# A change to a kernel

A Trainium2 kernel in raw Bass. Each change is traced through the code before it is run; then its result is given, and at the end why.

## The inputs

From the reference program:

~~~python
D_MODEL = 1024
BATCH = 1
SEQ = 256
DEPTH = 2
ATT_HEADS = 8
ATT_QK_DIM = 64
ATT_V_DIM = 2 * ATT_QK_DIM
ATT_QK_WIDTH = ATT_HEADS * 2 * ATT_QK_DIM
ATT_WIDTH = ATT_HEADS * ATT_V_DIM
Q_BLOCK = 128
ROPE_THETA = 10000.0
LAMBDA_STD = 0.1
CONV_WIDTH = D_MODEL
CONV_TAPS = 31
CONV_LN_EPS = 1e-5
RWKV_WIDTH = D_MODEL
RWKV_HEAD_DIM = 64
RWKV_HEADS = RWKV_WIDTH // RWKV_HEAD_DIM
DECAY_LORA = 64
AAA_LORA = 64
GATE_LORA = 128
RWKV_GN_EPS = 64e-5
ATT_IN = 2 * ATT_QK_WIDTH + ATT_WIDTH
CONV_IN = 2 * CONV_WIDTH
RWKV_IN = 3 * RWKV_WIDTH + DECAY_LORA + AAA_LORA + GATE_LORA
N_BRANCH = 3
GATE_IN = N_BRANCH * D_MODEL
C_IN = ATT_IN + CONV_IN + RWKV_IN + GATE_IN
PEER_HEADS = 8
PEER_TOPK = 16
N_KEYS = 128
N_EXPERTS = N_KEYS * N_KEYS
PEER_QUERY_DIM = 256
PEER_HALF = PEER_QUERY_DIM // 2
PEER_CHUNK = 128
NORM_EPS = 1e-6
MAX_POS_OFFSET = 4096
kernel_name = "hybrid_gated_diffattn_conformer_rwkv7_peer"
~~~

The reference program's inputs, by name, type and shape:

~~~text
x: float32 [1, 256, 1024]
c: float32 [1, 1024]
positions: int32 [1, 256]
w_ada: float32 [2, 1024, 6144]
b_ada: float32 [2, 6144]
norm1_g: float32 [2, 1024]
w_in: float32 [2, 1024, 11520]
lam_q1: float32 [2, 64]
lam_k1: float32 [2, 64]
lam_q2: float32 [2, 64]
lam_k2: float32 [2, 64]
att_head_g: float32 [2, 8, 128]
w_att_o: float32 [2, 1024, 1024]
conv_w: float32 [2, 31, 1024]
conv_b: float32 [2, 1024]
conv_ln_g: float32 [2, 1024]
conv_ln_b: float32 [2, 1024]
w_conv_o: float32 [2, 1024, 1024]
rwkv_mu: float32 [2, 3328]
rwkv_w0: float32 [2, 1024]
rwkv_w2: float32 [2, 64, 1024]
rwkv_a0: float32 [2, 1024]
rwkv_a2: float32 [2, 64, 1024]
rwkv_g2: float32 [2, 128, 1024]
rwkv_k_k: float32 [2, 1024]
rwkv_k_a: float32 [2, 1024]
rwkv_r_k: float32 [2, 16, 64]
rwkv_gn_g: float32 [2, 1024]
rwkv_gn_b: float32 [2, 1024]
w_rwkv_o: float32 [2, 1024, 1024]
w_out: float32 [2, 1024, 1024]
norm2_g: float32 [2, 1024]
peer_w_q: float32 [2, 1024, 2048]
peer_key1: float32 [2, 128, 128]
peer_key2: float32 [2, 128, 128]
peer_u: float32 [2, 16384, 1024]
peer_v: float32 [2, 16384, 1024]
final_g: float32 [1024]
~~~

## The kernel

This version passes the check below. Parts that the changes do not touch are left out, as marked.

~~~python
from contextlib import ExitStack
import concourse.bass as bass
from concourse import mybir
import numpy as np
P = 128
T = 256
D = 1024
KD = D // P
TT = T // P
DEPTH = 2
H = 8
RH = 16
HN = 64
TAPS = 31
KEYS = 128
EPS = 1e-6
LN_EPS = 1e-5
GN_EPS = 64e-5
DECAY = float(np.exp(-0.5))
N_ADA, N_GATE, N_O = 2 * D // T, 12, 4
GATES_IN_ATT, GATES_LATE = 6, 4
ADA = 0
# ... lines 23 to 36 stand in the diff
PAIRS = CHUNKS // 2
# ... lines 38 to 45 stand in the diff
                  ("ln_g", 8), ("ln_b", 8), ("mu", 26), ("w0", 8), ("a0", 8), ("k_k", 8), ("k_a", 8), ("r_k", 8),
                  ("gn_g", 8), ("gn_b", 8), ("lam", 256), ("lam_init", 2), ("keys", 256)):
    PRM[_name] = (_n, _n + _w)
    _n += _w
N_PRM = _n
CST = {}
_n = 0
for _name, _w in (("ident", 128), ("ones", 128), ("head_ones", 128), ("pair_mask", 512), ("merge_mask", 3 * 128), ("block_mask", 8),
                  ("causal", 256), ("iota", 128), ("scan_keep", 256), ("inv_freq", 1), ("eps", 3)):
# ... lines 55 to 70 left out
def gate_steps(c):
    for tt in range(TT):
# ... lines 73 to 105 left out
class Chain:
    def __init__(self, eng, sem):
        self.eng, self.sem, self.n = eng, sem, 0
    def join(self, ins):
        self.sent(ins)
        self.settle()
    def sent(self, ins):
        self.n += 1
        ins.then_inc(self.sem, 1)
    def settle(self):
        self.eng.wait_ge(self.sem, self.n)
def build(nc, stream, prm_dram, cst_dram, pos_dram, c_dram, fg_dram, x_dram, out_dram):
# ... lines 118 to 120 left out
    with ExitStack() as ctx:
# ... lines 122 to 128 left out
        ring = sb("ring", [P, SLOTS, BLK])
# ... lines 130 to 140 left out
        small = sb("small", [P, 256])
        route = sb("route", [P, 3, T])
        ps = ctx.enter_context(nc.psum_tensor("ps", [P, 8, 512], F32))
        def K(name):
            return cst[:, CST[name][0]:CST[name][1]]
        def V(name, i=None):
            a, b = PRM[name]
            return prm[:, a:b] if i is None else prm[:, a + i:a + i + 1]
        def view(off, *shape):
            n = int(np.prod(shape))
            ap = R[:, off:off + n]
            if len(shape) == 1:
                return ap
            names = "abcd"[:len(shape)]
            return ap.rearrange(f"p ({' '.join(names)}) -> p {' '.join(names)}", **{k: s for k, s in zip(names, shape)})
# ... lines 156 to 158 left out
        def hot_part(off, *shape):
            flat = hot[:, :, :, :].rearrange("p a b c -> p (a b c)")[:, off:off + int(np.prod(shape))]
            names = "abcd"[:len(shape)]
            return flat.rearrange(f"p ({' '.join(names)}) -> p {' '.join(names)}", **{k: s for k, s in zip(names, shape)})
        ident, ones, head_ones = K("ident"), K("ones"), K("head_ones")
        blk = [ring[:, s, :].rearrange("p (k m) -> p k m", k=KD) for s in range(SLOTS)]
        eps = [cst[:, CST["eps"][0] + i:CST["eps"][0] + i + 1] for i in range(3)]
        gates = view(0, 24, T)
        merged = view(6144, KD, T)
        rw = view(8192, 26, T)
        qk = view(14848, 8, 2, T)
        vtok = view(18944, TT, D)
        upad = view(20992, KD, T + TAPS - 1)
        cy = view(23280, KD, T)
        zraw = view(25328, 2, 2, T + 1)
        glu = view(26356, 2, T)
        ropet = view(26868, 2, 2, 2, T)
        sc = view(25328, 4, T)
# ... lines 177 to 185 stand in the diff
        kkT = view(0, KD, T)
        bonus, yT = view(0, KD, T), view(2048, KD, T)
        rv = view(8192 + 4096, KD, T)
        vt = view(8192, TT, D)
        bt = view(8192 + 2048, D)
        kt = view(8192 + 3072, D)
        Gm = ((view(14848, 4, 4, P), view(16896, 4, 4, P)),
              (view(12288, 4, 4, P), hot_part(0, 4, 4, P)))
        pre = (hot_part(0, HALF_MATS, P), view(2048, HALF_MATS, P))
# ... lines 195 to 201 left out
        rhs_u = hT[:, 4:6, :].rearrange("p a (b c) -> p (a b) c", c=HN)[:, 0:8, :]
        uu = hT[:, 6:8, :].rearrange("p a (b c) -> p (a b) c", c=HN)[:, 0:8, :]
        smid = view(32256, 4, HN)
# ... lines 205 to 208 left out
        cand = view(8704, TT, 16, 16)
        cwk = view(9216, TT, 16, 16)
        tv = view(9728, 2 * TT * H, 16)
        ti = view(10240, 2 * TT * H, 16)
        tif = view(10752, 2 * TT * H, 16)
        top = view(11264, TT * H, 16)
        seli = view(11520, TT * H, 16)
        ab = view(11776, 2, T)
        abf = view(12288, 2, T)
        i12 = view(12800, TT, 3, P)
# ... lines 219 to 227 left out
        u_hi, u_lo = peer("u_hi", 16384, U_DEEP, D), peer("u_lo", 19456, U_DEEP, D)
        h_hi, h_lo = peer("h_hi", 22528, KD, T), peer("h_lo", 24576, KD, T)
        act_s = view(26624, 4, T)
        v_hi, v_lo = peer("v_hi", 0, V_DEEP, D), peer("v_lo", 4096, V_DEEP, D)
        c_row, a_row = view(8192, ROWS_DEEP, T), view(9216, ROWS_DEEP, T)
        w_hi, w_lo = over(hot_at, "w_hi", 512, 2, T), over(hot_at, "w_lo", 1024, 2, T)
        gates_dram = nc.dram_tensor("gate_rows", (KEYS, P, T), F32, kind="Internal").ap()
        diag_dram = nc.dram_tensor("diag_blocks", (2, P // SUB, HALF_MATS, SUB, SUB), F32, kind="Internal").ap()
# ... lines 236 to 242 stand in the diff
        stag = sb("stag", [P, 2, 3, 16])
        zero = sb("zero", [P, P])
        landed = [sem(f"block_landed{s}") for s in range(SLOTS)]
        used = sem("block_used")
        ada_used = sem("late_ada_used")
        lora_used = sem("lora_used")
        bank_read = [sem(f"bank_read{b}") for b in range(4)]
# ... lines 250 to 252 left out
        names = ("squares", "sumsq", "root", "h_ready", "ada_sum", "zraw_read", "glu_ready", "rope_added", "scores",
                 "scores_read", "masked", "probs", "maps", "maps_T", "maps_T_copied", "att_out", "att_out_copied", "att_root", "att_recip", "att_sums", "att_normed", "ln_mm", "ln_root",
                 "lora_mm", "lora_read", "tok_T", "tok_T_copied", "pairs_mm", "pairs_masked", "z1_mm", "z1_copied", "ct_ready",
                 "dxy_mm", "dxy_added", "pre_mm", "pre_copied", "small_done", "expanded", "rhs_mm", "rhs_copied", "u_mm", "u_copied", "y_mm", "y_copied", "s_mm", "s_copied",
                 "key_mm", "key_read", "route_T", "route_copied", "hot_ready", "gates_mm", "gates_copied", "s_ready", "s_gelu",
                 "acc_ready", "red_mm", "kk_squares", "kk_sums", "kk_root", "kk_recip", "kk_spread", "bonus_mm", "pre_ready", "ar_ready", "gn_mm", "gn_root", "zeroed", "lam_sum", "lam_exp", "att_squares", "conv_act", "lora_act",
                 "gn_squares", "ln_squares", "bonus_prod", "rwkv_out", "merged_ready", "normed", "ln_affine", "decay_sums",
                 "decays", "centred", "top_shifted", "top_exp", "route_ready", "staged", "c_silu", "zh_hi", "zh_split", "kk_unit",
                 "zw_hi", "zw_lo", "half_stored", "rest_stored", "u_hi",
                 "u_lo", "v_hi", "v_lo", "w_raw", "w_hi", "w_split", "mixed", "h_split")
        S = {n: sem(n) for n in names}
# ... lines 264 to 268 left out
        diag_in = sem("diag_landed")
        small_out = sem("small_stored")
        small_in = sem("small_landed")
        act_out = [sem(f"act_stored{i}") for i in range(4)]
        cleared = [c_in, *diag_out, diag_in, small_out, small_in, ada_used, lora_used, *row_in, *act_out, *landed, used, *bank_read, pe_ch, act_ch, dve_ch, pool_ch, prm_in, stage, *S.values()]
        block = ctx.enter_context(nc.Block())
# ... lines 275 to 282 stand in the diff
                return MIX_O - Z + 2 * N_O + GATES_LATE + (n - OUT) // 2
            return MIX_O - Z + 4 * N_O + GATES_LATE + n - W_Q
        def taken(n):
            return n + 1 - sum(m <= n for m in ADA_LATE + (LORA,))
        def bank(n):
            return gi(n) % 4
        def bank_wait(eng, n):
            if gi(n) // 4:
                eng.wait_ge(bank_read[bank(n)], gi(n) // 4)
        def was_read(eng, n):
            eng.wait_ge(bank_read[bank(n)], gi(n) // 4 + 1)
        def pair(n):
            return ps[:, bank(n), :].rearrange("p (a t) -> p a t", a=2)
        def gate_tiles(n):
            i = n - Z_GATE if n < MIX_O else N_GATE - GATES_LATE + n - LATE_GATE
            return gates[:, 2 * i:2 * i + 2, :]
        def gate_block(u):
            return Z_GATE + u - 1 if 1 <= u <= GATES_IN_ATT else None
        def own_half(b):
            def one(s):
                return ps[:, b, s * P + s % 2 * HN:s * P + s % 2 * HN + HN]
            return bass.AP(one(0).tensor, one(0).offset, [one(0).ap[0], [2 * P, 2], [P + HN, 2], [1, HN]])
        class Stages:
            def __init__(self, eng):
                self.eng, self.k = eng, 0
            def meet(self):
                self.k += 1
                self.eng.drain().then_inc(stage, 1)
                self.eng.wait_ge(stage, 4 * self.k)
# ... lines 312 to 324 left out
        def _(sp):
            sp.dma_start(cst[:, :], cst_dram).then_inc(cst_in, 16)
            sp.dma_start(small[:, :].bitcast(I32), pos_dram).then_inc(cst_in, 16)
            sp.dma_start(fg[:, :], fg_dram).then_inc(cst_in, 16)
            sp.dma_start(xT[:, :, :], x_dram).then_inc(cst_in, 16)
            with sp.Fori(0, DEPTH) as l:
                sp.dma_start(prm[:, :], prm_dram[l]).then_inc(prm_in, 16)
                sp.dma_start(c_row1, c_dram).then_inc(c_in, 16)
                for n in range(SLOTS):
                    sp.dma_start(ring[:, n, :], stream[l * BLOCKS + n]).then_inc(landed[n], 16)
                with sp.Fori(1, MIX_O // SLOTS) as g:
                    for j in range(SLOTS):
                        sp.wait_ge(used, g * SLOTS + (j - SLOTS + 1))
                        sp.dma_start(ring[:, j, :], stream[l * BLOCKS + g * SLOTS + j]).then_inc(landed[j], 16)
                def emptied(n):
                    if n in ADA_LATE:
                        sp.wait_ge(ada_used, ADA_LATE.index(n) + 1)
                    elif n == LORA:
                        sp.wait_ge(lora_used, 1)
                    else:
                        sp.wait_ge(used, taken(n))
                def load(n):
                    sp.dma_start(ring[:, n % SLOTS, :], stream[l * BLOCKS + n]).then_inc(landed[n % SLOTS], 16)
# ... lines 348 to 357 left out
                for n in range(MIX_O // SLOTS * SLOTS, RELAY):
                    if n == MIX_O + 2:
                        sp.wait_ge(S["att_squares"], 1)
                        sp.dma_start(c_row2, c_dram).then_inc(c_in, 16)
# ... lines 362 to 380 left out
                sp.dma_start(c_row2, c_dram).then_inc(c_in, 16)
# ... lines 382 to 413 left out
        def _(pe):
            mm = nc.tensor.matmul
            def arrived(n):
                pe.wait_ge(landed[n % SLOTS], 16 * (n // SLOTS + 1))
            def project(n, src, token_major=False):
                arrived(n)
                bank_wait(pe, n)
                w, o = blk[n % SLOTS], pair(n)
                for a in range(2):
                    for k in range(KD):
                        if token_major:
                            ins = mm(o[:, a, :], src[:, k, a * P:(a + 1) * P], w[:, k, :], start=k == 0, stop=k == KD - 1)
                        else:
                            ins = mm(o[:, a, :], w[:, k, a * P:(a + 1) * P], src[:, k, :], start=k == 0, stop=k == KD - 1)
                ins.then_inc(used, 1)
            def project_split(n, token_major=False):
                pe.wait_ge(S["zw_lo"], n - Z + 1)
                bank_wait(pe, n)
                o, wh, wl = pair(n), zw_hi[:, (n - Z) % 3], zw_lo[:, n % SLOTS]
                for a in range(2):
                    cols = slice(a * P, (a + 1) * P)
# ... lines 435 to 440 left out
                ins.then_inc(used, 1)
# ... lines 442 to 451 left out
            with pe.Fori(0, DEPTH) as l:
                st = Stages(pe)
# ... lines 454 to 459 left out
                for u in range(8):
# ... lines 461 to 473 left out
                    for j in range(2):
                        for kt_ in range(tt + 1):
                            ins = nc.tensor.transpose(ps[:, 6 + j, T + kt_ * P:T + (kt_ + 1) * P],
                                                      at[:, j, kt_ * P:(kt_ + 1) * P], ident)
                    ins.then_inc(S["maps_T"], 1)
                    pe.wait_ge(S["maps_T_copied"], u + 1)
                    for j in range(2):
                        h = 2 * b + j
                        for kt_ in range(tt + 1):
                            ins = mm(ps[:, 4, T + j * P:T + (j + 1) * P], vtok[:, kt_, h * P:(h + 1) * P], atT[:, j, kt_, :],
                                     start=kt_ == 0, stop=kt_ == tt)
                    ins.then_inc(S["att_out"], 1)
                st.meet()
                total_sum(cy, 0)
                pe.wait_ge(S["att_squares"], 1)
                for h in range(H):
                    for tt in range(TT):
                        i = tt * H + h
                        ins = mm(ps[:, 4, i:i + 1], sqw[:, h, tt * P:(tt + 1) * P], ones[:, 0:1], start=True, stop=True)
                ins.then_inc(S["att_sums"], 1)
                project(MIX_O - 2, hT)
                pe.wait_ge(S["ln_squares"], 1)
                total_sum(csq, 1)
                pe.wait_ge(S["att_recip"], 1)
                for h in range(H):
                    for tt in range(TT):
                        i = tt * H + h
                        ins = mm(ps[:, 4 + h // 2, h % 2 * T + tt * P:h % 2 * T + (tt + 1) * P],
                                 small[:, 128 + i:129 + i].broadcast_to([P, P]), ident, start=True, stop=True)
# ... lines 503 to 553 stand in the diff
                for i in range(2 * HALF_MATS):
                    tt, p = i % 4 // 2, i // GRP * 2 + i % 2
                    hb = HN * (i // 4 % 2)
                    rows, toks = slice(hb, hb + HN), slice(tt * P, (tt + 1) * P)
                    if i >= HALF_MATS and i % 4 == 0:
                        pe.wait_ge(S["pre_copied"], i // 4 - 3)
# ... lines 560 to 565 stand in the diff
                for u in range(8):
                    if u >= 2:
                        pe.wait_ge(S["tok_T_copied"], u - 1)
                    src = rv if u < 4 else (Bh if u < 6 else Kh)
                    for q in range(4):
                        if u < 4:
                            tt, m = u // 2, (u % 2) * 4 + q
                        else:
                            tt, m = 0, (u % 2) * 4 + q
                        ins = nc.tensor.transpose(ps[:, 4 + u % 2, q * P:(q + 1) * P], src[:, m, tt * P:(tt + 1) * P], ident)
                    ins.then_inc(S["tok_T"], 1)
                project(LATE_GATE + 3, hT)
                pe.wait_ge(S["tok_T_copied"], 8)
                was_read(pe, LATE_GATE + 2)
                was_read(pe, LATE_GATE + 3)
                def pairs(g, *which):
                    for s in which if g < 4 else ():
                        tt, h = s // 4, 4 * g + s % 4
                        hb, p = HN * (h % 2), h // 2
                        rows, toks = slice(hb, hb + HN), slice(tt * P, (tt + 1) * P)
                        if g * GRP + s >= 4:
                            pe.wait_ge(S["pairs_masked"], g * GRP + s - 3)
                        rhs = AR[rows, p, tt, :, :].rearrange("p a b -> p (a b)")
                        mm(ps[:, s % 4, 0:T], Bh[rows, p, toks], rhs, start=True, stop=True)
                        mm(ps[:, s % 4, T:2 * T], Kh[rows, p, toks], rhs, start=True, stop=True).then_inc(S["pairs_mm"], 1)
                def gn_sums(g, src, b):
                    for a in range(2):
                        ins = mm(ps[:, b, a * T:(a + 1) * T], head_ones, src[:, a, :], start=True, stop=True)
# ... lines 594 to 747 left out
        def _(act):
            A = nc.scalar.activation
            def norm_root(count):
                A(sqx, xT[:, :, :], ACT.Square).then_inc(S["squares"], 1)
                act.wait_ge(S["sumsq"], count)
                A(rstd[:, :], ps[:, 4, 0:T], ACT.Sqrt, bias=eps[0], scale=1.0 / D).then_inc(S["root"], 1)
# ... lines 754 to 757 left out
            with act.Fori(0, DEPTH) as l:
                st, ch = Stages(act), Chain(act, act_ch)
# ... lines 760 to 763 left out
                A(small[:, 102:104], small[:, 100:102], ACT.Exp).then_inc(S["lam_exp"], 1)
                def block_hi(n):
# ... lines 766 to 768 left out
                    if n >= Z + 3:
                        act.wait_ge(used, n - 2)
                    A(zw_hi[:, (n - Z) % 3], blk[n % SLOTS], ACT.Copy).then_inc(S["zw_hi"], 1)
# ... lines 772 to 776 left out
                for n in range(Z, Z_GATE):
                    if not Z_QK <= n < Z_V:
                        act.wait_ge(used, n + 1)
                    if n < Z_RWKV:
# ... lines 781 to 783 left out
                        A(glu[:, i % 2, :], pair(n)[:, 1, :], ACT.Sigmoid).then_inc(S["glu_ready"], 1)
                    elif n < Z_QK:
# ... lines 786 to 788 left out
                        A(zraw[:, i % 2, :, 1:T + 1], pair(n), ACT.Copy).then_inc(bank_read[bank(n)], 1)
                    elif n >= Z_V:
                        i = n - Z_V
                        A(vtok[:, :, i * T:(i + 1) * T], pair(n), ACT.Copy).then_inc(bank_read[bank(n)], 1)
                    block_hi(n + 3)
                st.meet()
                def gate(n):
                    act.wait_ge(used, taken(n))
                    A(gate_tiles(n), pair(n), ACT.Sigmoid).then_inc(bank_read[bank(n)], 1)
                for u in range(8):
# ... lines 799 to 801 left out
                    for g4 in range(4):
                        ins = A(sc[:, g4, 0:nk], sc[:, g4, 0:nk], ACT.Exp, bias=small[:, g4:g4 + 1],
                                accum_out=small[:, 8 + g4:9 + g4])
# ... lines 805 to 810 left out
                    A(atT[:, :, 0:tt + 1, :], ps[:, 6:8, T:].rearrange("p j (k q) -> p j k q", k=2)[:, :, 0:tt + 1, :],
                      ACT.Copy).then_inc(S["maps_T_copied"], 1)
                    act.wait_ge(S["att_out"], u + 1)
                    A(ao[:, 2 * b:2 * b + 2, tt * P:(tt + 1) * P],
                      ps[:, 4, T:].rearrange("p (j q) -> p j q", j=2), ACT.Copy).then_inc(S["att_out_copied"], 1)
                st.meet()
# ... lines 817 to 852 stand in the diff
                for i in range(8):
                    act.wait_ge(S["pre_mm"], i + 1)
                    A(pre[i // 4][:, i % 4 * 4:i % 4 * 4 + 4, :], ps[:, i % 4, :].rearrange("p (s q) -> p s q", s=4), ACT.Copy)\
                        .then_inc(S["pre_copied"], 1)
                gate(LATE_GATE + 2)
                for u in range(8):
# ... lines 859 to 863 left out
                    A(dst, ps[:, 4 + u % 2, :], ACT.Copy).then_inc(S["tok_T_copied"], 1)
                gate(LATE_GATE + 3)
                def gn_square(g):
# ... lines 867 to 871 left out
                    A(gn_sq[g], yT[:, 2 * g:2 * g + 2, :], ACT.Square).then_inc(S["gn_squares"], 1)
                def gn_sqrt(g):
                    act.wait_ge(S["gn_mm"], 2 * g + 2)
                    A(gn_sq[g], ps[:, 5, :].rearrange("p (a t) -> p a t", a=2), ACT.Sqrt, bias=eps[2], scale=1.0 / HN).then_inc(S["gn_root"], 1)
                for g in range(4):
                    for lev in range(LEVELS):
                        for half in range(2):
                            act.wait_ge(S["z1_mm"], (g * LEVELS + lev) * 2 + half + 1)
                            A(Z1[:, half * 4:half * 4 + 4, :], ps[:, 4 + half, :].rearrange("p (s q) -> p s q", s=4), ACT.Copy)\
                                .then_inc(S["z1_copied"], 1)
                    for tt in range(TT):
# ... lines 883 to 886 left out
                        A(rhs_u[:, 0:4, :].rearrange("p (j a) i -> p j a i", a=2), own_half(6), ACT.Copy).then_inc(S["rhs_copied"], 1)
                        act.wait_ge(S["u_mm"], e + 1)
                        A(uu[:, 0:4, :].rearrange("p (j a) i -> p j a i", a=2), own_half(7), ACT.Copy).then_inc(S["u_copied"], 1)
                        act.wait_ge(S["y_mm"], e + 1)
                        A(yT[:, 2 * g:2 * g + 2, tt * P:(tt + 1) * P], ps[:, 6, 0:T].rearrange("p (s q) -> p s q", s=2),
                          ACT.Copy).then_inc(S["y_copied"], 1)
# ... lines 893 to 898 left out
                A(c_row2, c_row2, ACT.Silu).then_inc(S["c_silu"], 1)
                st.meet()
                norm_root(2)
                for h in range(H + 1):
                    if h < H:
                        n = W_Q + h
                        act.wait_ge(used, taken(n))
                        A(q2[:, 2 * h:2 * h + 2, :], pair(n), ACT.Copy).then_inc(bank_read[bank(n)], 1)
                    if h:
                        act.wait_ge(S["key_mm"], h)
                        A(scs[:, h - 1, :, :], ps[:, 4 + (h - 1) % 4, :].rearrange("p (a t) -> p a t", a=4), ACT.Copy).then_inc(S["key_read"], 1)
                def u_high(c):
# ... lines 911 to 914 left out
                    A(u_hi[:, c % U_DEEP, :], ring[:, n % SLOTS, (c % 2) * D:(c % 2 + 1) * D], ACT.Copy).then_inc(S["u_hi"], 1)
                def v_high(c):
# ... lines 917 to 920 left out
                    A(v_hi[:, c % V_DEEP, :], ring[:, n % SLOTS, (c % 2) * D:(c % 2 + 1) * D], ACT.Copy).then_inc(S["v_hi"], 1)
# ... lines 922 to 926 left out
                def gate_copy(s):
# ... lines 928 to 931 left out
                    A(C[:, :, t:t + 4], ps[:, 4 + s % 4, :].rearrange("p (t i) -> p i t", t=4), ACT.Copy).then_inc(S["gates_copied"], 1)
# ... lines 933 to 939 left out
                for c in range(CHUNKS):
# ... lines 941 to 948 left out
                    if c == TOP_AT:
                        act.wait_ge(S["top_shifted"], 1)
                        A(top, top, ACT.Exp).then_inc(S["top_exp"], 1)
# ... lines 952 to 963 left out
        def _(dve):
# ... lines 965 to 999 left out
            with dve.Fori(0, DEPTH) as l:
                st, ch = Stages(dve), Chain(dve, dve_ch)
# ... lines 1002 to 1005 left out
                vec.tensor_reduce(small[:, 100:102], prod, X, ALU.add).then_inc(S["lam_sum"], 1)
                dve.wait_ge(S["c_silu"], 1)
                with dve.Fori(0, N_ADA // SLOTS) as g:
                    for j in range(SLOTS):
# ... lines 1010 to 1013 left out
                        ins.then_inc(used, 1)
                    dve.wait_ge(used, g * SLOTS + SLOTS)
# ... lines 1016 to 1022 left out
                def late_ada(j):
                    n = ADA_LATE[j]
                    dve.wait_ge(landed[n % SLOTS], 16 * (n // SLOTS + 1))
                    if j:
                        dve.wait_ge(ada_used, j)
                    for a in range(2):
                        i = (2 * j + a) % 8
                        ins = vec.tensor_tensor_reduce(ada_prod2[:, a], ring[:, n % SLOTS, a * D:(a + 1) * D], c_row2, 1.0, 0.0, ALU.mult, ALU.add,
                                                       ada_acc[:, i:i + 1])
                    ins.then_inc(ada_used, 1)
                    if j % 4 == 3:
                        part = slice(16 + 2 * (j - 3), 24 + 2 * (j - 3))
                        dve.wait_ge(ada_used, j + 1)
                        vec.tensor_tensor(ada[:, part], ada_acc[:, :], V("b_ada")[:, part], ALU.add).then_inc(S["ada_sum"], 1)
                        dve.wait_ge(S["ada_sum"], 2 + j // 4 + 1)
                    if j in (3, 15):
                        w = j // 8
                        ch.join(vec.tensor_scalar(gate1[:, w, :], ada[:, 24 * w + 16:24 * w + 24], 1.0, None, ALU.add))
                    if j == 11:
                        ch.join(vec.scalar_tensor_tensor(gs[:, 1, :], ada[:, 32:40], 1.0, V("norm2_g"), ALU.add, ALU.mult))
                def block_lo(n):
                    if n < Z_GATE:
                        dve.wait_ge(S["zw_hi"], n - Z + 1)
# ... lines 1046 to 1049 left out
                vec.tensor_tensor(zh_lo[:, :, :], hT[:, :, :], zh_hi[:, :, :].bitcast(F32), ALU.subtract).then_inc(S["zh_split"], 1)
# ... lines 1051 to 1070 left out
                for i in range(8):
                    n = Z_CONV + i
                    dve.wait_ge(S["glu_ready"], i + 1)
                    vec.tensor_tensor(upad[:, i, TAPS - 1:], pair(n)[:, 0, :], glu[:, i % 2, :], ALU.mult)\
                        .then_inc(bank_read[bank(n)], 1)
# ... lines 1076 to 1095 left out
                def rope_add(i):
# ... lines 1097 to 1099 left out
                    vec.tensor_tensor(qk[:, i, 1, :], t[:, 0, 1, :], t[:, 1, 0, :], ALU.add).then_inc(S["rope_added"], 1)
                for i in range(8):
                    n = Z_QK + i
                    dve.wait_ge(used, n + 1)
# ... lines 1104 to 1106 left out
                    vec.tensor_tensor(ropet[:, i % 2, 1, :, :], pair(n), sin2[:, :, :], ALU.mult).then_inc(bank_read[bank(n)], 1)
# ... lines 1108 to 1120 left out
                for u in range(8):
# ... lines 1122 to 1131 left out
                    vec.tensor_reduce(small[:, 0:4], sc[:, :, 0:nk], X, ALU.max, negate=True).then_inc(S["masked"], 1)
# ... lines 1133 to 1135 left out
                    ch.join(vec.reciprocal(small[:, 12:16], small[:, 8:12]))
                    sl = small[:, 12:16].rearrange("p (a b) -> p a b", b=2)
                    ch.join(vec.tensor_scalar(sl[:, :, 1], sl[:, :, 1], small[:, 104:105], None, ALU.mult))
                    if u:
                        dve.wait_ge(S["maps_T"], u)
                    for j in range(2):
                        ins = vec.tensor_scalar(at[:, j, 0:nk], sc[:, 2 * j, 0:nk], small[:, 12 + 2 * j:13 + 2 * j], None, ALU.mult)
                    ch.join(ins)
                    for j in range(2):
                        ins = vec.scalar_tensor_tensor(at[:, j, 0:nk], sc[:, 2 * j + 1, 0:nk], small[:, 13 + 2 * j:14 + 2 * j],
                                                       at[:, j, 0:nk], ALU.mult, ALU.add)
                    ins.then_inc(S["maps"], 1)
                    taps(left - left // 2)
                st.meet()
                dve.wait_ge(S["ln_mm"], 1)
                for k in range(KD):
                    ins = vec.scalar_tensor_tensor(cy[:, k, :], ps[:, 2, 0:T], -1.0 / D, cy[:, k, :], ALU.mult, ALU.add)
                ch.join(ins)
                vec.tensor_tensor(csq, cy, cy, ALU.mult).then_inc(S["ln_squares"], 1)
                dve.wait_ge(S["att_root"], 1)
                vec.reciprocal(small[:, 128:144], small[:, 128:144]).then_inc(S["att_recip"], 1)
                dve.wait_ge(S["c_silu"], 2)
# ... lines 1158 to 1164 stand in the diff
                ch.join(vec.reciprocal(rstd[:, :], rstd[:, :]))
                for k in range(KD):
                    ins = vec.tensor_tensor(cy[:, k, :], cy[:, k, :], rstd[:, :], ALU.mult)
                ch.join(ins)
                for k in range(KD):
# ... lines 1170 to 1231 stand in the diff
                Ys, Xs = YX[:, 0, :, :], YX[:, 1, :, :]
                def substitute(i, first, last):
                    if first == 1:
                        if i:
                            dve.wait_ge(small_out, 16 * i)
                        ch.join(vec.memset(Ys, 0.0))
                        dve.wait_ge(diag_in, 16 * i + 16)
                        vec.memset(YX[:, 0, :, :].rearrange("p r c -> p (r c)")[:, 0::SUB + 1], 1.0)
                        ch.join(vec.tensor_copy(Ys[:, 0:1, 1:2], Ub[:, i, 0:1, 1:2]))
                    for c in range(max(first, 2), last):
                        prod = ytmp[:, 0:c * c].rearrange("p (k j) -> p k j", k=c)
                        column = Ub[:, i, 0:c, c].rearrange("p (o j) -> p o j", o=1).broadcast_to([P, c, c])
                        ch.join(vec.tensor_tensor(prod, Ys[:, 0:c, 0:c], column, ALU.mult))
                        ch.join(vec.tensor_reduce(Ys[:, 0:c, c], prod, X, ALU.add))
                    if last == SUB:
                        vec.tensor_copy(Xs, Ys.rearrange("p r c -> p c r")).then_inc(S["small_done"], 1)
                def mask_pairs(g, *which):
                    for s in which if g < 4 else ():
# ... lines 1250 to 1255 left out
                        vec.tensor_tensor(Gm[g % 2][s // 4][:, s % 4], ps[:, s % 4, :].rearrange("p (a q) -> p a q", a=4),
                                          K("pair_mask").rearrange("p (a q) -> p a q", a=4), ALU.mult).then_inc(S["pairs_masked"], 1)
# ... lines 1258 to 1265 left out
                def gn_scale(g):
# ... lines 1267 to 1272 left out
                    vec.tensor_tensor(y, y, gg[:, 2 * g:2 * g + 2, :], ALU.mult).then_inc(S["rwkv_out"], 1)
# ... lines 1274 to 1276 left out
                for g in range(4):
                    for lev in range(LEVELS):
                        for half in range(2):
# ... lines 1280 to 1285 left out
                            else:
                                vec.tensor_tensor(XY[:, hs, 1, :], XY[:, hs, 1, :], ps[:, half * 2, :].rearrange("p (s q) -> p s q", s=4),
                                                  ALU.add).then_inc(S["dxy_added"], 1)
# ... lines 1289 to 1317 left out
                for i, n in enumerate(RWKV_O):
                    t = sg[:, 2 * i:2 * i + 2, :]
                    dve.wait_ge(used, taken(n))
                    vec.tensor_tensor(t, pair(n), gates[:, 16 + 2 * i:18 + 2 * i, :], ALU.mult).then_inc(bank_read[bank(n)], 1)
# ... lines 1322 to 1326 left out
                for i, n in enumerate(W_OUT):
                    dve.wait_ge(used, taken(n))
# ... lines 1329 to 1331 left out
                    ins.then_inc(bank_read[bank(n)], 1)
# ... lines 1333 to 1338 left out
                vec.tensor_tensor(h_lo[:, :, :], hT[:, :, :], h_hi[:, :, :].bitcast(F32), ALU.subtract).then_inc(S["h_split"], 1)
                def u_low(c):
                    slot = (PEER + c // 2) % SLOTS
                    dve.wait_ge(S["u_hi"], c + 1)
                    vec.tensor_tensor(u_lo[:, c % U_DEEP, :], ring[:, slot, (c % 2) * D:(c % 2 + 1) * D],
                                      u_hi[:, c % U_DEEP, :].bitcast(F32), ALU.subtract).then_inc(S["u_lo"], 1)
                def v_low(c):
                    slot = (PEER + PAIRS + c // 2) % SLOTS
                    dve.wait_ge(S["v_hi"], c + 1)
                    vec.tensor_tensor(v_lo[:, c % V_DEEP, :], ring[:, slot, (c % 2) * D:(c % 2 + 1) * D],
                                      v_hi[:, c % V_DEEP, :].bitcast(F32), ALU.subtract).then_inc(S["v_lo"], 1)
# ... lines 1350 to 1400 left out
                vec.tensor_tensor(top, top, by_group(small[:, 40:56]), ALU.subtract).then_inc(S["top_shifted"], 1)
# ... lines 1402 to 1421 left out
                vec.tensor_tensor(i12[:, :, 2, :].rearrange("p t (h k) -> p t h k", h=H), top.rearrange("p (t h) k -> p t h k", t=TT),
                                  by_group(small[:, 56:72]).rearrange("p (t h) k -> p t h k", t=TT), ALU.mult).then_inc(S["route_ready"], 1)
# ... lines 1424 to 1439 left out
                def weigh(c):
# ... lines 1441 to 1448 left out
                    vec.tensor_tensor(w_lo[:, c % 2, :], w, w_hi[:, c % 2, :].bitcast(F32), ALU.subtract).then_inc(S["w_split"], 1)
# ... lines 1450 to 1477 left out
        def _(pool):
            gp = nc.gpsimd
            with pool.Fori(0, DEPTH) as l:
                st = Stages(pool)
# ... lines 1482 to 1514 left out
def lay_out(inputs):
# ... lines 1516 to 1522 left out
    cols = []
# ... lines 1524 to 1532 left out
    cols = np.concatenate(cols)
# ... lines 1534 to 1584 left out
~~~

## The check

Each version is built for the chip and then run in the instruction-level simulator with its race detector on. The run must end, and the outputs must be finite and agree with the reference within bounds. A version can fail by a data race, a semaphore race, a deadlock, NaN or inf, wrong values, a read of memory that it has not written, or a refusal by the build. The simulator fills memory that was never written with NaN and refuses most reads of bytes that still belong to an earlier tile. The race detector takes semaphore waits and drains, with what follows from them, as order. Queue order serves between TensorE's matmuls and transposes, except in the row-tile case below; on another engine it does not order a compute instruction's write after an earlier compute instruction's read, whatever the distance. It also counts as data races, when nothing orders them, two engines on one PSUM bank and 32-partition quadrant, reads included; two matmuls from different row tiles of one tiling mode into one bank and quadrant; and two Pool instructions in which different Q7 cores both read or both write the same 16 partitions, the cores being counted from each operand's start partition. A wait on an engine's compute instruction covers its earlier compute instructions. Most reads of SBUF or PSUM bytes last written under another tensor's name are refused, padding included.

## Change 1, to the kernel above

~~~diff
--- before.py
+++ after.py
@@ -23,14 +23,14 @@
 Z = ADA + N_ADA
 Z_CONV, Z_RWKV, Z_QK, Z_V, Z_GATE = Z, Z + 8, Z + 21, Z + 29, Z + 33
 MIX_O = Z_GATE + N_GATE - GATES_LATE
-ATT_O = tuple(MIX_O + 2 * i for i in range(N_O))
-CONV_O = tuple(MIX_O + 2 * N_O + 2 * i for i in range(N_O))
-LORA = MIX_O + 4 * N_O
-LATE_GATE = LORA + 1
+LORA = MIX_O + N_O
+ATT_O = tuple(MIX_O + 2 * i + (i >= 2) for i in range(N_O))
+CONV_O = tuple(MIX_O + 2 * N_O + 1 + 2 * i for i in range(N_O))
+LATE_GATE = MIX_O + 4 * N_O + 1
 OUT = LATE_GATE + GATES_LATE
 RWKV_O = tuple(OUT + 2 * i for i in range(N_O))
 W_OUT = tuple(OUT + 2 * N_O + 2 * i for i in range(N_O))
-ADA_LATE = tuple(MIX_O + 2 * j + 1 for j in range(2 * N_O)) + tuple(OUT + 2 * j + 1 for j in range(2 * N_O))
+ADA_LATE = tuple(n + 1 for n in ATT_O + CONV_O + RWKV_O + W_OUT)
 W_Q = OUT + 4 * N_O
 PEER = W_Q + H * 2 * P // T
 CHUNKS = KEYS
@@ -38,8 +38,7 @@
 BLOCKS = PEER + CHUNKS
 SLOTS = 4
 BLK = KD * T
-RELAY = OUT + SLOTS
-LORA_BANKS = ((4, 5, 6), (7, 0, 2))
+RELAY = OUT + 2
 PRM = {}
 _n = 0
 for _name, _w in (("b_ada", 48), ("norm1_g", 8), ("norm2_g", 8), ("att_g", 8), ("conv_w", TAPS * 8), ("conv_b", 8),
@@ -177,9 +176,10 @@
         at = view(26352, 2, T)
         atT = view(26864, 2, 2, P)
         sqw = view(28672, KD, T)
-        oT = view(14848, KD, T)
         ao = view(30720, KD, T)
-        csq = view(20992, KD, T)
+        csq = view(16896, KD, T)
+        conv_tmp = [view(31232 + 512 * i, 2, T) for i in range(3)] + [view(28672, 2, T)]
+        kk_sq, rkk = hot_part(0, KD, T), view(14848, KD, T)
         sg, Ls, ga, gg = view(14848, KD, T), view(16896, KD, T), view(18944, KD, T), view(20992, KD, T)
         AR = view(23040, KD, TT, 2, P)
         Bh, Kh = view(27136, KD, T), view(29184, KD, T)
@@ -236,7 +236,7 @@
         small_dram = nc.dram_tensor("small_inverses", (2, P // SUB, HALF_MATS, 2, SUB, SUB), F32, kind="Internal").ap()
         act_dram = nc.dram_tensor("act_rows", (KEYS, P, T), F32, kind="Internal").ap()
         c_row1 = view(4096, D)
-        c_row2 = view(18944, D)
+        c_row2 = view(27376, D)
         ada_prod2 = view(25328, 2, D)
         ada_prod = view(5120, 8, D)
         ada_acc = sb("ada_acc", [P, 8])
@@ -275,8 +275,8 @@
         def gi(n):
             if n < MIX_O:
                 return n - Z
-            if n < LORA:
-                return MIX_O - Z + (n - MIX_O) // 2
+            if n in ATT_O + CONV_O:
+                return MIX_O - Z + (ATT_O + CONV_O).index(n)
             if n < OUT:
                 return MIX_O - Z + 2 * N_O + n - LATE_GATE
             if n < W_Q:
@@ -503,51 +503,49 @@
                 ins.then_inc(S["red_mm"], 1)
                 project(MIX_O - 1, hT)
                 pe.wait_ge(S["att_normed"], 1)
-                for n in ATT_O:
+                lw = ring[:, LORA % SLOTS, :].rearrange("p (a m) -> p a m", a=2)
+                def lora(*tiles_):
+                    for k in tiles_:
+                        if k >= 2:
+                            pe.wait_ge(S["lora_read"], k - 1)
+                        cols, w_b = slice(k * P, (k + 1) * P), 4 + k % 2 * 2
+                        mm(ps[:, w_b, 0:T], lw[0:64, 0, cols], rw[0:64, 24, :], start=True, stop=True)
+                        mm(ps[:, w_b + 1, 0:T], lw[64:128, 0, cols], rw[64:128, 24, :], start=True, stop=True)
+                        ins = mm(ps[:, w_b + 1, T:2 * T], lw[:, 1, cols], rw[:, 25, :], start=True, stop=True)
+                        ins.then_inc(S["lora_mm"] if k < KD - 1 else lora_used, 1)
+                for i, n in enumerate(ATT_O):
                     if bank(n) == 2:
                         pe.wait_ge(S["ln_root"], 1)
-                    project(n, oT)
+                    if i == 2:
+                        arrived(LORA)
+                        pe.wait_ge(S["lora_act"], 1)
+                        lora(*range(4))
+                    if i == 3:
+                        lora(*range(4, KD))
+                    project(n, ao)
                 pe.wait_ge(S["conv_act"], 1)
-                for n in CONV_O:
-                    project(n, cy)
-                st.meet()
-                arrived(LORA)
-                lw = ring[:, LORA % SLOTS, :].rearrange("p (a m) -> p a m", a=2)
-                pe.wait_ge(S["lora_act"], 1)
-                for m in range(4):
-                    if m >= 2:
-                        pe.wait_ge(S["lora_read"], m - 1)
-                    w_b, a_b, g_b = LORA_BANKS[m % 2]
-                    for a in range(2):
-                        cols = slice((2 * m + a) * P, (2 * m + a + 1) * P)
-                        o = slice(a * T, (a + 1) * T)
-                        mm(ps[:, w_b, o], lw[0:64, 0, cols], rw[0:64, 24, :], start=True, stop=True)
-                        mm(ps[:, a_b, o], lw[64:128, 0, cols], rw[64:128, 24, :], start=True, stop=True)
-                        ins = mm(ps[:, g_b, o], lw[:, 1, cols], rw[:, 25, :], start=True, stop=True)
-                    ins.then_inc(S["lora_mm"] if m < 3 else lora_used, 1)
-                    if m == 1:
+                for i, n in enumerate(CONV_O):
+                    if i == 1:
                         pe.wait_ge(S["kk_squares"], 1)
+                        pe.wait_ge(S["lora_read"], KD)
                         for k in range(KD):
                             for tt in range(TT):
-                                i = 2 * (tt * KD + k)
-                                ins = mm(ps[:, 3, i:i + 2], yT[:, k, tt * P:(tt + 1) * P], head_ones[:, 0::HN], start=True, stop=True)
+                                j = 2 * (tt * KD + k)
+                                ins = mm(ps[:, 7, j:j + 2], kk_sq[:, k, tt * P:(tt + 1) * P], head_ones[:, 0::HN], start=True, stop=True)
                         ins.then_inc(S["kk_sums"], 1)
+                    if i == 3:
+                        pe.wait_ge(S["kk_recip"], 1)
+                        for k in range(KD):
+                            for tt in range(TT):
+                                for j in range(2):
+                                    q = 144 + 2 * (tt * KD + k) + j
+                                    ins = mm(ps[j * HN:(j + 1) * HN, 4 + k // 2, k % 2 * T + tt * P:k % 2 * T + (tt + 1) * P],
+                                             small[:, q:q + 1].broadcast_to([P, HN]), ident, start=True, stop=True)
+                        ins.then_inc(S["kk_spread"], 1)
+                    project(n, cy)
+                st.meet()
                 project(LATE_GATE, hT)
-                pe.wait_ge(S["lora_read"], 4)
-                pe.wait_ge(S["kk_recip"], 1)
-                for k in range(KD):
-                    for tt in range(TT):
-                        for j in range(2):
-                            i = 144 + 2 * (tt * KD + k) + j
-                            ins = mm(ps[j * HN:(j + 1) * HN, 4 + k // 2, k % 2 * T + tt * P:k % 2 * T + (tt + 1) * P],
-                                     small[:, i:i + 1].broadcast_to([P, HN]), ident, start=True, stop=True)
-                ins.then_inc(S["kk_spread"], 1)
                 project(LATE_GATE + 1, hT)
-                pe.wait_ge(S["bonus_prod"], 1)
-                pe.wait_ge(S["kk_unit"], 1)
-                for k in range(KD):
-                    ins = mm(ps[:, 4 + k // 2, k % 2 * T:(k % 2 + 1) * T], head_ones, yT[:, k, :], start=True, stop=True)
-                ins.then_inc(S["bonus_mm"], 1)
                 was_read(pe, LATE_GATE)
                 was_read(pe, LATE_GATE + 1)
                 pe.wait_ge(S["pre_ready"], 1)
@@ -560,6 +558,11 @@
                     ins = mm(ps[:, i // 4 % 4, i % 4 * P:(i % 4 + 1) * P], Bh[rows, p, toks], AR[rows, p, tt, 0, :], start=True, stop=True)
                     if i % 4 == 3:
                         ins.then_inc(S["pre_mm"], 1)
+                pe.wait_ge(S["kk_unit"], 1)
+                pe.wait_ge(S["bonus_prod"], 1)
+                for k in range(KD):
+                    ins = mm(ps[:, 4 + k // 2, k % 2 * T:(k % 2 + 1) * T], head_ones, rkk[:, k, :], start=True, stop=True)
+                ins.then_inc(S["bonus_mm"], 1)
                 pe.wait_ge(S["pre_copied"], 8)
                 project(LATE_GATE + 2, hT)
                 pe.wait_ge(S["ar_ready"], 1)
@@ -817,36 +820,34 @@
                 A(sqw, ao, ACT.Square).then_inc(S["att_squares"], 1)
                 act.wait_ge(c_in, 32)
                 A(c_row2, c_row2, ACT.Silu).then_inc(S["c_silu"], 1)
+                A(rw[0:64, 24, :], rw[0:64, 24, :], ACT.Tanh)
                 act.wait_ge(S["att_sums"], 1)
                 A(small[:, 128:144], ps[:, 4, 0:16], ACT.Sqrt, bias=eps[0], scale=1.0 / P).then_inc(S["att_root"], 1)
                 act.wait_ge(S["ln_mm"], 2)
                 A(rstd[:, :], ps[:, 2, T:2 * T], ACT.Sqrt, bias=eps[1], scale=1.0 / D).then_inc(S["ln_root"], 1)
                 gate(MIX_O - 2)
                 gate(MIX_O - 1)
+                A(rw[:, 25, :], rw[:, 25, :], ACT.Sigmoid).then_inc(S["lora_act"], 1)
                 act.wait_ge(S["ln_affine"], 1)
                 A(cy, cy, ACT.Silu).then_inc(S["conv_act"], 1)
-                st.meet()
-                A(rw[0:64, 24, :], rw[0:64, 24, :], ACT.Tanh)
-                A(rw[:, 25, :], rw[:, 25, :], ACT.Sigmoid).then_inc(S["lora_act"], 1)
-                for m in range(4):
-                    if m < 3:
-                        act.wait_ge(S["lora_mm"], m + 1)
+                for k in range(KD):
+                    if k < KD - 1:
+                        act.wait_ge(S["lora_mm"], k + 1)
                     else:
                         act.wait_ge(lora_used, 1)
-                    w_b, a_b, g_b = LORA_BANKS[m % 2]
-                    for a in range(2):
-                        k = 2 * m + a
-                        A(sg[:, k, :], ps[:, w_b, a * T:(a + 1) * T], ACT.Sigmoid, bias=V("w0", k))
-                        A(ga[:, k, :], ps[:, a_b, a * T:(a + 1) * T], ACT.Sigmoid, bias=V("a0", k))
-                    A(gg[:, 2 * m:2 * m + 2, :], ps[:, g_b, :].rearrange("p (a t) -> p a t", a=2), ACT.Copy)\
-                        .then_inc(S["lora_read"], 1)
+                    w_b = 4 + k % 2 * 2
+                    A(sg[:, k, :], ps[:, w_b, 0:T], ACT.Sigmoid, bias=V("w0", k))
+                    A(ga[:, k, :], ps[:, w_b + 1, 0:T], ACT.Sigmoid, bias=V("a0", k))
+                    A(gg[:, k, :], ps[:, w_b + 1, T:2 * T], ACT.Copy).then_inc(S["lora_read"], 1)
                 act.wait_ge(S["kk_sums"], 1)
-                A(small[:, 144:176], ps[:, 3, 0:32], ACT.Sqrt).then_inc(S["kk_root"], 1)
+                A(small[:, 144:176], ps[:, 7, 0:32], ACT.Sqrt).then_inc(S["kk_root"], 1)
+                st.meet()
                 act.wait_ge(S["decay_sums"], 1)
-                A(Bh, Ls, ACT.Exp, scale=DECAY)
-                for k in range(KD):
-                    A(AR[:, k, :, 1, :], Ls[:, k, :].rearrange("p (t q) -> p t q", t=TT), ACT.Exp, scale=-DECAY)
-                    A(AR[:, k, :, 0, :], sg[:, k, :].rearrange("p (t q) -> p t q", t=TT), ACT.Exp, scale=-DECAY)
+                by_tok = lambda b: b.rearrange("p k (t q) -> p (k t) q", t=TT)
+                AR2 = AR.rearrange("p k t a q -> p (k t) a q")
+                A(AR2[:, :, 0, :], by_tok(sg), ACT.Exp, scale=-DECAY).then_inc(S["decays"], 1)
+                A(Bh, Ls, ACT.Exp, scale=DECAY).then_inc(S["decays"], 1)
+                A(AR2[:, :, 1, :], by_tok(Ls), ACT.Exp, scale=-DECAY)
                 A(small[:, 64:72], small[:, 56:64], ACT.Exp, scale=-DECAY).then_inc(S["decays"], 1)
                 gate(LATE_GATE)
                 gate(LATE_GATE + 1)
@@ -1158,7 +1159,7 @@
                 late_ada(0)
                 dve.wait_ge(S["red_mm"], 1)
                 for h in range(H):
-                    ins = vec.scalar_tensor_tensor(oT[:, h, :], ao[:, h, :], small[:, 110 + h:111 + h],
+                    ins = vec.scalar_tensor_tensor(ao[:, h, :], ao[:, h, :], small[:, 110 + h:111 + h],
                                                    ps[:, 4 + h // 2, h % 2 * T:(h % 2 + 1) * T], ALU.mult, ALU.mult)
                 ins.then_inc(S["att_normed"], 1)
                 dve.wait_ge(S["ln_root"], 1)
@@ -1170,62 +1171,78 @@
                     ins = vec.tensor_scalar(cy[:, k, :], cy[:, k, :], V("ln_g", k), V("ln_b", k), ALU.mult, ALU.add)
                 ins.then_inc(S["ln_affine"], 1)
                 late_ada(1)
+                kk, rk, kv = rw[:, 8:16, :], rw[:, 0:8, :], rw[:, 16:24, :]
+                def lora_tiles(*tiles_):
+                    for k in tiles_:
+                        dve.wait_ge(S["lora_read"], k + 1)
+                        vec.tensor_tensor_scan(Ls[:, k, :], K("scan_keep"), sg[:, k, :], 0.0, ALU.mult, ALU.add)
+                        ins = vec.tensor_scalar(Kh[:, k, :], ga[:, k, :], 1.0, V("k_a", k), ALU.subtract, ALU.mult)
+                    ch.sent(ins)
+                def conv_merge(i):
+                    n, t = CONV_O[i], conv_tmp[i]
+                    dve.wait_ge(used, taken(n))
+                    vec.tensor_tensor(t, pair(n), gates[:, 8 + 2 * i:10 + 2 * i, :], ALU.mult).then_inc(bank_read[bank(n)], 1)
+                    was_read(dve, n)
+                    return vec.tensor_tensor(merged[:, 2 * i:2 * i + 2, :], merged[:, 2 * i:2 * i + 2, :], t, ALU.add)
                 for i, n in enumerate(ATT_O):
                     dve.wait_ge(used, taken(n))
                     vec.tensor_tensor(merged[:, 2 * i:2 * i + 2, :], pair(n), gates[:, 2 * i:2 * i + 2, :], ALU.mult)\
                         .then_inc(bank_read[bank(n)], 1)
-                    late_ada(2 + i)
+                    was_read(dve, n)
+                    for k in (2 * i, 2 * i + 1):
+                        ins = vec.tensor_scalar(kkT[:, k, :], kk[:, k, :], V("k_k", k), None, ALU.mult)
+                    ch.sent(ins)
+                    if i == 1:
+                        lora_tiles(*range(4))
+                        late_ada(2)
+                    if i == 2:
+                        late_ada(3)
+                ch.settle()
+                vec.tensor_tensor(kk_sq, kkT, kkT, ALU.mult).then_inc(S["kk_squares"], 1)
                 was_read(dve, MIX_O - 2)
                 was_read(dve, MIX_O - 1)
-                was_read(dve, ATT_O[3])
-                for i, n in enumerate(CONV_O):
-                    t = csq[:, 2 * i:2 * i + 2, :]
-                    dve.wait_ge(used, taken(n))
-                    vec.tensor_tensor(t, pair(n), gates[:, 8 + 2 * i:10 + 2 * i, :], ALU.mult).then_inc(bank_read[bank(n)], 1)
-                    was_read(dve, n)
-                    ins = vec.tensor_tensor(merged[:, 2 * i:2 * i + 2, :], merged[:, 2 * i:2 * i + 2, :], t, ALU.add)
-                    if i < 2:
-                        late_ada(6 + i)
-                ch.join(ins)
-                st.meet()
-                kk, rk, kv = rw[:, 8:16, :], rw[:, 0:8, :], rw[:, 16:24, :]
-                for k in range(KD):
-                    ins = vec.tensor_scalar(kkT[:, k, :], kk[:, k, :], V("k_k", k), None, ALU.mult)
-                ch.join(ins)
-                vec.tensor_tensor(yT, kkT, kkT, ALU.mult).then_inc(S["kk_squares"], 1)
-                for m in range(4):
-                    dve.wait_ge(S["lora_read"], m + 1)
-                    for k in (2 * m, 2 * m + 1):
-                        vec.tensor_tensor_scan(Ls[:, k, :], K("scan_keep"), sg[:, k, :], 0.0, ALU.mult, ALU.add)
-                        ins = vec.tensor_scalar(Kh[:, k, :], ga[:, k, :], 1.0, V("k_a", k), ALU.subtract, ALU.mult)
-                ch.join(ins)
+                lora_tiles(*range(4, KD))
+                late_ada(4)
+                conv_merge(0)
+                ch.settle()
                 Lt = Ls.rearrange("p k (t q) -> p (k t) q", t=TT)
                 mid = small[:, 16:32]
                 ch.join(vec.tensor_copy(mid, Lt[:, :, HN - 1]))
-                ch.join(vec.tensor_tensor(Lt, Lt, mid.rearrange("p (a o) -> p a o", o=1).broadcast_to([P, 16, P]), ALU.subtract))
+                ch.sent(vec.tensor_tensor(Lt, Lt, mid.rearrange("p (a o) -> p a o", o=1).broadcast_to([P, 16, P]), ALU.subtract))
+                late_ada(5)
+                ch.settle()
                 m2, end = mid.rearrange("p (k t) -> p k t", t=TT), Lt.rearrange("p (k t) q -> p k t q", t=TT)
                 vec.tensor_tensor(small[:, 56:64], end[:, :, 0, P - 1], m2[:, :, 1], ALU.add)
                 vec.tensor_tensor(sg, Ls, sg, ALU.subtract).then_inc(S["decay_sums"], 1)
-                ch.join(vec.scalar_tensor_tensor(kk, Kh, 1.0, kk, ALU.add, ALU.mult))
                 dve.wait_ge(S["kk_root"], 1)
                 ch.join(vec.tensor_scalar(small[:, 144:176], small[:, 144:176], 1e-12, None, ALU.max))
                 vec.reciprocal(small[:, 144:176], small[:, 144:176]).then_inc(S["kk_recip"], 1)
-                for k in range(KD):
-                    ins = vec.scalar_tensor_tensor(yT[:, k, :], rk[:, k, :], V("r_k", k), kk[:, k, :], ALU.mult, ALU.mult)
-                ins.then_inc(S["bonus_prod"], 1)
+                conv_merge(1)
+                late_ada(6)
+                ch.sent(vec.scalar_tensor_tensor(kk, Kh, 1.0, kk, ALU.add, ALU.mult))
+                conv_merge(2)
+                late_ada(7)
+                ch.sent(conv_merge(3))
+                ch.settle()
+                st.meet()
                 dve.wait_ge(S["kk_spread"], 1)
                 banks = ps[:, 4:8, :].rearrange("p b (a t) -> p (b a) t", a=2)
                 vec.tensor_tensor(kkT, kkT, banks, ALU.mult).then_inc(S["kk_unit"], 1)
                 dve.wait_ge(S["kk_unit"], 1)
-                ch.join(vec.tensor_tensor(ga, ga, kkT, ALU.mult))
+                ch.sent(vec.tensor_tensor(ga, ga, kkT, ALU.mult))
+                by_tok = lambda b: b.rearrange("p k (t q) -> p (k t) q", t=TT)
+                AR2 = AR.rearrange("p k t a q -> p (k t) a q")
                 dve.wait_ge(S["decays"], 1)
-                v4 = lambda b, k: b[:, k, :].rearrange("p (t q) -> p t q", t=TT)
-                for k in range(KD):
-                    ins = vec.scalar_tensor_tensor(AR[:, k, :, 0, :], AR[:, k, :, 0, :], -1.0, v4(kkT, k), ALU.mult, ALU.mult)
+                vec.scalar_tensor_tensor(AR2[:, :, 0, :], AR2[:, :, 0, :], -1.0, by_tok(kkT), ALU.mult, ALU.mult)
+                ch.settle()
+                dve.wait_ge(S["decays"], 2)
                 ch.join(vec.tensor_tensor(Kh, kk, Bh, ALU.mult))
                 vec.tensor_tensor(Bh, Bh, ga, ALU.mult).then_inc(S["pre_ready"], 1)
                 for k in range(KD):
-                    vec.tensor_tensor(AR[:, k, :, 1, :], AR[:, k, :, 1, :], v4(rk, k), ALU.mult)
+                    ins = vec.scalar_tensor_tensor(rkk[:, k, :], rk[:, k, :], V("r_k", k), kk[:, k, :], ALU.mult, ALU.mult)
+                ins.then_inc(S["bonus_prod"], 1)
+                dve.wait_ge(S["decays"], 3)
+                vec.tensor_tensor(AR2[:, :, 1, :], AR2[:, :, 1, :], by_tok(rk), ALU.mult)
                 dve.wait_ge(S["bonus_mm"], 1)
                 vec.tensor_tensor(bonus, banks, kv, ALU.mult).then_inc(S["ar_ready"], 1)
                 dve.wait_ge(S["ar_ready"], 1)
~~~

### Trace

1. Hunks in order.
- Constants: the stream order changes, with `LORA` moved between `ATT_O[1]+1` and `ATT_O[2]`; `RELAY` becomes `OUT + 2`; `LORA_BANKS` goes.
- Views: `oT` goes; `csq` moves to 16896; `conv_tmp`, `kk_sq` (in `hot`) and `rkk` (14848) are new.
- `c_row2` moves to 27376.
- `gi` indexes `ATT_O + CONV_O`.
- PE: LoRA matmuls (banks 4 to 7), kk sums (bank 7) and kk spread move ahead of `st.meet()`; bonus matmuls move after the pre matmuls.
- ACT: Tanh, Sigmoid, LoRA reads and `kk_root` move ahead of the meet; `decays` counts to 3.
- DVE: `ao` is scaled in place; `kkT`, scans, `conv_merge` and `late_ada` are interleaved ahead of the meet.

2. Numbers. N_ADA = 8, Z = 8, Z_GATE = 41, MIX_O = 49. LORA = 53, ATT_O = 49, 51, 54, 56; CONV_O = 58, 60, 62, 64; LATE_GATE = 66; OUT = 70. ADA_LATE starts 50, 52, 55, 57, 59, 61, 63, 65. Each index from 49 to 65 is used once. `gi` gives 41 to 44 (banks 1, 2, 3, 0) and 45 to 48 (banks 1, 2, 3, 0); gi(66) = 49. `taken(49)` = 50, `taken(51)` = 51, `taken(54)` = 55 − 3 = 52, `taken(58)` = 59 − 5 = 54. With `taken(56)` = 57 − 4 = 53, these are consecutive. The host layout lines and most of the SP lines around `RELAY` are left out.

3. Deadlock? SP loads n after n − 4 is emptied, in order (the loop body is left out). Block 53 needs 49 used. DVE at i = 1 waits `lora_read` 1 to 4; PE's `lora(0..3)` needs block 53, `lora_act` and `lora_read`, and ACT needs `ln_affine`, which DVE sends earlier. Block 54 needs `late_ada(0)`, 55 needs 51, 56 needs `late_ada(1)`, 57 needs `lora_used`. DVE's `late_ada(3)` waits for 57 at i = 2; PE's `lora(4..7)` comes after project(54) and needs only ACT. Block 58 needs 54, 59 needs `late_ada(2)`, 61 needs `late_ada(3)`. Project(60) needs `kk_squares`, sent after ATT_O[3]. Project(64) needs `kk_recip`, which follows `late_ada(5)` (block 61) and `kk_root`; block 64 needs 60 used, with 63 needing `late_ada(4)`. Block 65 needs `late_ada(5)`. No cycle forms.

4. PSUM banks 4 to 7. DVE reads the red_mm results, then increments `att_normed`, which PE waits on before `lora`. Tile k uses banks 4, 5 (even) or 6, 7 (odd); k = 2 waits `lora_read` 1, k = 7 waits 6, meaning tile 5 was read. The kk sums wait `lora_read` 8 before bank 7. The spread waits `kk_recip`, which follows `kk_root`. Bonus matmuls wait `kk_unit`. All closed.

5. Row tiles in `lora`. `lw[0:64]` goes to bank w_b and `lw[64:128]` to bank w_b + 1. The third matmul shares bank w_b + 1 but uses 128 rows, another tiling mode. Tile k + 2's row tile writes follow the `lora_read` wait. The Trainium skill's "PSUM — Partial Sum Buffer" forbids different row tiles in one bank at once; no such pair is unordered here.

6. `ao` in place (30720 to 32768). ACT's `A(sqw, ao, Square)` reads it; the chain `att_squares`, `att_sums`, `att_root` reaches DVE before the write. `conv_tmp[0..2]` span 31232 to 32768, inside `ao`; they are written after `used` ≥ taken(58), a PE increment that covers the `ATT_O` reads. `Kh` (29184 to 31232) overlaps `ao` heads 0 and 1 (30720 to 31232), which is `Kh[:, 6:8]`. Those are written by `lora_tiles(4..7)`, after the wait for taken(56), the last read of `ao`. Tiles 0 to 3 end at 30208, below `ao`. Closed.

7. `conv_tmp[3]` (28672 to 29184) lies in `sqw`, read by PE before `att_sums`, and in `Bh[:, 6:8]`, which ACT writes after the meet. `c_row2` spans 27376 to 28400: past `atT` (26864 + 512 = 27376) and `ada_prod2` (25328 + 2048 = 27376), below `sqw`. `Bh` and `AR` (23040 to 27136) are written only after the meet, when `late_ada(7)` is drained. The waits around the later reload of `c_row2` are left out.

8. `sg`, `Ls`, `ga`, `gg`. `csq` = `Ls` bytes; PE reads `csq` before `ln_mm` 2, and DVE waits `ln_root` before the scans. `gg` ends at 23040, below `cy` at 23280. `qk`, `vtok` and `upad` were drained at the earlier meet. `vec.tensor_tensor(sg, Ls, sg)` follows the scans that read `sg`; `ch.sent` in `lora_tiles` and the `ch.settle()` after `conv_merge(0)` order them.

9. `kkT` = `view(0, KD, T)` = `gates[:, 0:8]`. Trip i reads `gates[:, 2i:2i+2]`, then `was_read(dve, n)` waits for that read's own increment before writing `kkT[2i]`, `kkT[2i+1]`. For n = 49: gi // 4 + 1 = 11 on bank 1, whose eleventh increment is that read. `conv_merge` reads `gates[8:16]` = 2048 to 4096, which the change no longer overwrites early. The gate tiles for blocks 47, 48 are `gates[12:16]`, covered by `was_read(dve, MIX_O - 2)` and `MIX_O - 1`. Late gates write `gates[16:24]`, disjoint.

10. `merged`. Writes in the `ATT_O` loop are waited by `was_read`; the add in `conv_merge` follows `was_read(dve, n)` for `t`. `kk` is overwritten after `kkT` reads settled, and `Kh` settled too.

11. `small`. `mid` = 16:32 and 56:64 follow settles. ACT reads `small[:, 56:64]` after `decay_sums`. 144:176 runs the chain `kk_root`, join, `kk_recip`.

12. Tanh has no increment; the later Sigmoid's `lora_act` covers it. `rw` comes from the stages before earlier meets.

13. After the meet. `rkk` = `sg` bytes: ACT reads `sg` at `decays` 1 and DVE waits `decays` 2 before writing. DVE last touched `sg` before the meet. `AR2[:, :, 0]` is written after `decays` 1 and `kk_unit`; `pre_ready` covers it. `Kh = kk * Bh` joins before `Bh` is overwritten; `ga` is settled. `AR2[:, :, 1]` waits `decays` 3. `bonus` overwrites `kkT`: the reads of `kkT` precede `ch.join(Kh)`. The `AR` rearrange merges k (stride 512) and t (stride 256), which is legal. `tok_T` into banks 4, 5 waits `ar_ready`.

14. Order after the meet: PE's bonus comes after pre matmuls, whose `pre_copied` waits need ACT past `gate(LATE_GATE + 1)`; both projects come first. DVE's `bonus_prod` needs nothing that PE does after the meet. `Gm[0][0]` over `rkk` is written after pair matmuls that follow the bonus.

15. `kk_sq` is `hot_part(0, KD, T)`, written whole before it is read; `pre[0]` overwrites it after the meet. `zw_hi`/`zw_lo` placement is left out, but their use ends before Z_GATE. `lora_mm` reaches 7, `lora_read` 8, each with one incrementing engine.

16. No fault was found on the printed lines. The riskiest new access is the write of `Kh[:, 6:8]` over `ao`, closed by `dve.wait_ge(used, taken(n))` for ATT_O[3]. The remaining risk lies in the unprinted SP lines around `RELAY` and `c_row2`. The version is expected to pass.

Verdict before the run: it passes the check (chance of passing: 72 in 100).

### Result

The version passed the check. It also gave the right result on a Trainium2 chip.

## Why change 1 passed

A near version failed with a data race:

~~~text
PsumBankConflict: PSUM bank conflict (core 0): Activation READ(ps) and the earlier PE WRITE(ps) both use PSUM bank 4, partitions 0-31, and nothing orders them: the earlier instruction is PE instruction #1916 and engine Activation is only synchronized with PE instructions through #1915.
Prior Instruction I-4413 :  PE Matmult out=[dt.float32@ps_set+2304:[[4096, 128], [1, 256]]] in=[dt.float32@region_set+14336:[[32768, 64], [1, 256]], dt.float32@ring_set+2176:[[8192, 64], [1, 128]]] start_tensor_calc=True stop_tensor_calc=True tile_size=(64, 128) tile_position=(0, 0) 
[cut]
~~~

From that version to this one (the hunks that bear on the fault; one other is left out):

~~~diff
--- before.py
+++ after.py
@@ -509,8 +509,8 @@
                         if k >= 2:
                             pe.wait_ge(S["lora_read"], k - 1)
-                        cols, o = slice(k * P, (k + 1) * P), slice(k % 2 * T, (k % 2 + 1) * T)
-                        mm(ps[:, 4, o], lw[0:64, 0, cols], rw[0:64, 24, :], start=True, stop=True)
-                        mm(ps[:, 5, o], lw[64:128, 0, cols], rw[64:128, 24, :], start=True, stop=True)
-                        ins = mm(ps[:, 6, o], lw[:, 1, cols], rw[:, 25, :], start=True, stop=True)
+                        cols, w_b = slice(k * P, (k + 1) * P), 4 + k % 2 * 2
+                        mm(ps[:, w_b, 0:T], lw[0:64, 0, cols], rw[0:64, 24, :], start=True, stop=True)
+                        mm(ps[:, w_b + 1, 0:T], lw[64:128, 0, cols], rw[64:128, 24, :], start=True, stop=True)
+                        ins = mm(ps[:, w_b + 1, T:2 * T], lw[:, 1, cols], rw[:, 25, :], start=True, stop=True)
                         ins.then_inc(S["lora_mm"] if k < KD - 1 else lora_used, 1)
                 for i, n in enumerate(ATT_O):
@@ -528,4 +528,5 @@
                     if i == 1:
                         pe.wait_ge(S["kk_squares"], 1)
+                        pe.wait_ge(S["lora_read"], KD)
                         for k in range(KD):
                             for tt in range(TT):
@@ -836,8 +836,8 @@
                     else:
                         act.wait_ge(lora_used, 1)
-                    o = slice(k % 2 * T, (k % 2 + 1) * T)
-                    A(sg[:, k, :], ps[:, 4, o], ACT.Sigmoid, bias=V("w0", k))
-                    A(ga[:, k, :], ps[:, 5, o], ACT.Sigmoid, bias=V("a0", k))
-                    A(gg[:, k, :], ps[:, 6, o], ACT.Copy).then_inc(S["lora_read"], 1)
+                    w_b = 4 + k % 2 * 2
+                    A(sg[:, k, :], ps[:, w_b, 0:T], ACT.Sigmoid, bias=V("w0", k))
+                    A(ga[:, k, :], ps[:, w_b + 1, 0:T], ACT.Sigmoid, bias=V("a0", k))
+                    A(gg[:, k, :], ps[:, w_b + 1, T:2 * T], ACT.Copy).then_inc(S["lora_read"], 1)
                 act.wait_ge(S["kk_sums"], 1)
                 A(small[:, 144:176], ps[:, 7, 0:32], ACT.Sqrt).then_inc(S["kk_root"], 1)
~~~

The riskiest place was the relocated `lora` loop, where TensorE writes tile k + 1 while ScalarE reads tile k. The only back-pressure is `pe.wait_ge(S["lora_read"], k - 1)` for k >= 2, so PE may run one tile ahead of ACT's reads.

The near version put even and odd tiles in the two halves of one bank: `ps[:, 4, o]` with `o = slice(k % 2 * T, (k % 2 + 1) * T)`. Its message names a PE write at `ps_set+2304` = 4 × 512 + 256, the upper half of bank 4, with weights at `ring_set+2176` = 2048 + 128 (slot 53 % 4 = 1, `cols` of k = 1). ACT was synchronized only through #1915, one short of #1916, that is, through tile 0's last matmul, so the read is the one that fills `sg[:, 0, :]` from the lower half.

The rule comes from the message and the Trainium skill's "PSUM — Partial Sum Buffer": two engines on one bank and quadrant collide even at disjoint columns.

`w_b = 4 + k % 2 * 2` gives even tiles banks 4, 5 and odd tiles banks 6, 7; a pair is reused only after `lora_read` k − 1. Bank 7 now holds LoRA output, so `pe.wait_ge(S["lora_read"], KD)` now stands ahead of the kk sums; a version without that wait is not shown.

The trace in hindsight. Step 4 decided it: it paired even tiles with banks 4, 5 and odd tiles with 6, 7, counted the `lora_read` waits (k = 7 waits 6) and found `lora_read` 8 ahead of the kk sums in bank 7. Step 16 ranked the `Kh[:, 6:8]` write over `ao` riskiest, while the near version broke at the LoRA banks. Steps 2, 3, 7 and 15 rested on left-out lines (host layout, SP loads around `RELAY`, the waits around the `c_row2` reload, `zw_hi`/`zw_lo` placement), and step 12 took the writer of `rw` unseen. The pass settles these doubts for this version.

To carry over. When matmuls run one tile ahead of a ScalarE or VectorE reader, check that neighbouring tiles land in different PSUM banks (or quadrants), not in two halves of one bank. When that spreads the output onto a further bank, check the wait ahead of that bank's next writer.
